# Final RMS norm: folding the right half's sum into the left square pass and resplitting the last row block between the vector and scalar engines

A Trainium2 kernel in raw Bass, reviewed for correctness before it was run.

## The reference

~~~python
import jax, jax.numpy as jnp
from jax import lax
import numpy as np
D_MODEL = 1024
BATCH = 1
SEQ = 512
DEPTH = 2
CHUNK = 64
N_MIXERS = 2
FOX_HEADS = 16
FOX_HEAD_DIM = D_MODEL // FOX_HEADS
FOX_Q_BLOCK = 128
FOX_IN = 3 * D_MODEL + FOX_HEADS
GLA_HEADS = 4
GLA_KEY_DIM = D_MODEL // 2
GLA_VAL_DIM = D_MODEL
GLA_DK = GLA_KEY_DIM // GLA_HEADS
GLA_DV = GLA_VAL_DIM // GLA_HEADS
GLA_GATE_RANK = 16
GLA_GATE_TAU = 16.0
GLA_IN = 2 * GLA_KEY_DIM + GLA_VAL_DIM + GLA_GATE_RANK + GLA_VAL_DIM
D_FF = 4 * D_MODEL
EPS = 1e-6
N_FOX_LAYERS = (DEPTH + 1) // 2
N_GLA_LAYERS = DEPTH // 2
kernel_name = 'fox_gla_hybrid_trunk'
def rms_norm(x, g):
    xf = x.astype(jnp.float32)
    y = xf * lax.rsqrt(jnp.mean(xf * xf, axis=-1, keepdims=True) + EPS)
    return (y * g.astype(jnp.float32)).astype(x.dtype)
def fox_mixer(h, w_in, b_f, w_out):
    B, S, _ = h.shape
    H, HD, QB = FOX_HEADS, FOX_HEAD_DIM, FOX_Q_BLOCK
    proj = h @ w_in
    q, k, v, f_logit = jnp.split(proj, [D_MODEL, 2 * D_MODEL, 3 * D_MODEL], axis=-1)
    q = q.reshape(B, S, H, HD)
    k = k.reshape(B, S, H, HD)
    v = v.reshape(B, S, H, HD)
    log_f = jax.nn.log_sigmoid((f_logit + b_f).astype(jnp.float32))
    c = jnp.cumsum(log_f, axis=1).transpose(0, 2, 1)
    nqb = S // QB
    q_blocks = q.reshape(B, nqb, QB, H, HD).transpose(1, 0, 3, 2, 4)
    cq_blocks = c.reshape(B, H, nqb, QB).transpose(2, 0, 1, 3)
    t_blocks = jnp.arange(S).reshape(nqb, QB)
    k_pos = jnp.arange(S)
    scale = HD ** -0.5
    def block(args):
        qb, cqb, tb = args
        logits = jnp.einsum('bhqd,bshd->bhqs', qb, k).astype(jnp.float32) * scale
        logits = logits + cqb[..., :, None] - c[:, :, None, :]
        mask = k_pos[None, :] <= tb[:, None]
        logits = jnp.where(mask, logits, -jnp.inf)
        p = jax.nn.softmax(logits, axis=-1)
        return jnp.einsum('bhqs,bshd->bqhd', p.astype(v.dtype), v)
    o = lax.map(block, (q_blocks, cq_blocks, t_blocks))
    o = o.transpose(1, 0, 2, 3, 4).reshape(B, S, D_MODEL)
    return o @ w_out
def gla_mixer(h, w_in, w_gate_up, b_gate, g_norm, w_out):
    B, S, _ = h.shape
    H, DK, DV, C = GLA_HEADS, GLA_DK, GLA_DV, CHUNK
    n = S // C
    proj = h @ w_in
    splits = [GLA_KEY_DIM, 2 * GLA_KEY_DIM, 2 * GLA_KEY_DIM + GLA_VAL_DIM,
              2 * GLA_KEY_DIM + GLA_VAL_DIM + GLA_GATE_RANK]
    q, k, v, z_lr, r = jnp.split(proj, splits, axis=-1)
    g = jax.nn.log_sigmoid((z_lr @ w_gate_up + b_gate).astype(jnp.float32)) / GLA_GATE_TAU
    def to_chunks(t, d):
        return t.astype(jnp.float32).reshape(B, n, C, H, d).transpose(1, 0, 3, 2, 4)
    qc = to_chunks(q, DK) * (DK ** -0.5)
    kc = to_chunks(k, DK)
    vc = to_chunks(v, DV)
    bc = jnp.cumsum(to_chunks(g, DK), axis=3)
    causal = jnp.tril(jnp.ones((C, C), dtype=bool))
    def step(state, inp):
        qj, kj, vj, bj = inp
        diff = bj[:, :, :, None, :] - bj[:, :, None, :, :]
        decay = jnp.exp(jnp.where(causal[:, :, None], diff, -jnp.inf))
        attn = jnp.einsum('bhtk,bhsk,bhtsk->bhts', qj, kj, decay)
        o = jnp.einsum('bhts,bhsv->bhtv', attn, vj) + \
            jnp.einsum('bhtk,bhkv->bhtv', qj * jnp.exp(bj), state)
        b_last = bj[:, :, -1, :]
        k_dec = kj * jnp.exp(b_last[:, :, None, :] - bj)
        state = state * jnp.exp(b_last)[..., None] + jnp.einsum('bhsk,bhsv->bhkv', k_dec, vj)
        return state, o
    state0 = jnp.zeros((B, H, DK, DV), jnp.float32)
    _, o = lax.scan(step, state0, (qc, kc, vc, bc))
    o = o.transpose(1, 0, 3, 2, 4).reshape(B, S, H, DV)
    o = o * lax.rsqrt(jnp.mean(o * o, axis=-1, keepdims=True) + EPS) * g_norm.astype(jnp.float32)
    o = o * jax.nn.silu(r.astype(jnp.float32)).reshape(B, S, H, DV)
    return o.reshape(B, S, D_MODEL).astype(h.dtype) @ w_out
def sqrelu_mlp(h, w_up, w_down):
    return jnp.square(jax.nn.relu(h @ w_up)) @ w_down
def setup_inputs(seed: int = 0) -> dict:
    key = jax.random.key(seed)
    ks = jax.random.split(key, 14)
    D = D_MODEL
    nrm = jax.random.normal
    x = nrm(ks[0], (BATCH, SEQ, D), jnp.float32)
    fox_w_in = nrm(ks[1], (N_FOX_LAYERS, D, FOX_IN), jnp.float32) * D ** -0.5
    fox_b_f = jax.random.uniform(ks[2], (N_FOX_LAYERS, FOX_HEADS), jnp.float32, 0.0, 3.0)
    fox_w_out = nrm(ks[3], (N_FOX_LAYERS, D, D), jnp.float32) * D ** -0.5
    gla_w_in = nrm(ks[4], (N_GLA_LAYERS, D, GLA_IN), jnp.float32) * D ** -0.5
    gla_w_gate_up = nrm(ks[5], (N_GLA_LAYERS, GLA_GATE_RANK, GLA_KEY_DIM), jnp.float32) * GLA_GATE_RANK ** -0.5
    gla_b_gate = 0.1 * nrm(ks[6], (N_GLA_LAYERS, GLA_KEY_DIM), jnp.float32)
    gla_norm_g = 1.0 + 0.05 * nrm(ks[7], (N_GLA_LAYERS, GLA_DV), jnp.float32)
    gla_w_out = nrm(ks[8], (N_GLA_LAYERS, GLA_VAL_DIM, D), jnp.float32) * GLA_VAL_DIM ** -0.5
    mlp_w_up = nrm(ks[9], (DEPTH, D, D_FF), jnp.float32) * D ** -0.5
    mlp_w_down = nrm(ks[10], (DEPTH, D_FF, D), jnp.float32) * D_FF ** -0.5
    norm_mix_g = 1.0 + 0.05 * nrm(ks[11], (DEPTH, D), jnp.float32)
    norm_mlp_g = 1.0 + 0.05 * nrm(ks[12], (DEPTH, D), jnp.float32)
    norm_final_g = 1.0 + 0.05 * nrm(ks[13], (D,), jnp.float32)
    return {'x': x, 'fox_w_in': fox_w_in, 'fox_b_f': fox_b_f, 'fox_w_out': fox_w_out,
            'gla_w_in': gla_w_in, 'gla_w_gate_up': gla_w_gate_up, 'gla_b_gate': gla_b_gate,
            'gla_norm_g': gla_norm_g, 'gla_w_out': gla_w_out,
            'mlp_w_up': mlp_w_up, 'mlp_w_down': mlp_w_down,
            'norm_mix_g': norm_mix_g, 'norm_mlp_g': norm_mlp_g, 'norm_final_g': norm_final_g}
def reference(x, fox_w_in, fox_b_f, fox_w_out, gla_w_in, gla_w_gate_up, gla_b_gate,
              gla_norm_g, gla_w_out, mlp_w_up, mlp_w_down, norm_mix_g, norm_mlp_g,
              norm_final_g):
    h = x
    for i in range(DEPTH):
        j = i // N_MIXERS
        hn = rms_norm(h, norm_mix_g[i])
        if i % N_MIXERS == 0:
            h = h + fox_mixer(hn, fox_w_in[j], fox_b_f[j], fox_w_out[j])
        else:
            h = h + gla_mixer(hn, gla_w_in[j], gla_w_gate_up[j], gla_b_gate[j],
                              gla_norm_g[j], gla_w_out[j])
        h = h + sqrelu_mlp(rms_norm(h, norm_mlp_g[i]), mlp_w_up[i], mlp_w_down[i])
    return rms_norm(h, norm_final_g)
_drawn_inputs = setup_inputs
def setup_inputs(seed=0):
    import zlib
    import numpy as np
    out = dict(_drawn_inputs(seed))
    spreads = {}
    factors = {'gla_b_gate': 2.983, 'gla_norm_g': 3.142}
    for name, (base, spread) in spreads.items():
        noise = np.random.default_rng([zlib.crc32(name.encode()), seed]).standard_normal(out[name].shape)
        drawn = base * np.exp(spread * noise) if base else spread * noise
        out[name] = __import__('jax').numpy.asarray(drawn.astype(out[name].dtype))
    for name, factor in factors.items():
        out[name] = (out[name] * factor).astype(out[name].dtype)
    return out
~~~

## The kernel before

This version passed the check below.

Parts that the change does not touch are left out, as marked.

~~~python
from contextlib import ExitStack
import concourse.bass as bass
from concourse import mybir
F32 = mybir.dt.float32
F32R = mybir.dt.float32r
BF16 = mybir.dt.bfloat16
I32 = mybir.dt.int32
U8 = mybir.dt.uint8
ALU = mybir.AluOpType
ACT = mybir.ActivationFunctionType
ds = bass.ds
P = 128
S = 512
TB = S // P
D = 1024
KT = D // P
EPS = 1e-6
LO_ROW, GATE_ROWS = 32, 48
Z_LO_ROW, UP_LO_ROW = 64, 96
DFF = 4 * D
FOX_H = 16
FOX_HD = D // FOX_H
PAIRS = FOX_H // 2
GLA_H = 4
GLA_K = D // 2
DK = GLA_K // GLA_H
DV = D // GLA_H
RANK = 16
TAU = 16.0
ROOT_D = 32.0
ROOT_DV = 16.0
assert ROOT_D ** 2 == D and ROOT_DV ** 2 == DV
LEVELS = 7
HALF = P // 2
SCALINGS = 2 * LEVELS - 1
KEYS = (P, 72, 96, 112, 120, 124, 126, 128)
MASKED = 1e30
FAR = 3e38
TRI = P * TB * (TB + 1) // 2
OFF = [P * t * (t + 1) // 2 for t in range(TB)]
SCORES = ((3, 2, 0), (2, 3, 0), (1, 4, 0), (0, 4, 2 * P))
PIECES = (tuple((t, 0, t * P) for t in range(4)),
          tuple((t, 1, (t - 1) * P) for t in range(1, 4)) + ((3, 3, 3 * P),),
          tuple((t, 2, (t - 2) * P) for t in range(2, 4)))
WIDTH = (512, 512, 256)
LEVEL_BANK = (0, 1)
QK_BANK = (0, 6)
GAIN = (0, 2, 1, 3)
SLOTS = 4
UNIT = 2048
V_U = ((0, 1), (3, 4))
QK_U = (2, 5, 6, 7, 8, 9, 10, 11)
V_BANKS = ((0, 1, 2, 3), (5, 6, 7, 1))
FOX_OUT_U = 12
MLP0_U = FOX_OUT_U + 4
GROUPS = DFF // D
WINO_UNITS = 11
U0, U1, U2, U3, W11, T1, T2, W22, T3, W21, T4 = range(WINO_UNITS)
HI_SLOT = (0, 1, 3, 1, 2, 0, 1, 2, 0, 1, 2)
STAGE = (0, 1, 2, 0, 3, 3, 3, 0, 1, 2, 3)
LEFT_FOR = (W21 - WINO_UNITS, T4 - WINO_UNITS, U0, U2, T4 - WINO_UNITS, U1, W11, T1, T2, W22, T3)
WINO_LOADS = ((U0, 0, T3 - WINO_UNITS), (U1, 1, T3 - WINO_UNITS), (U2, 2, T4 - WINO_UNITS),
              (W11, 3, T4 - WINO_UNITS), (U3, 0, U0), (T3, 1, U1), (W21, 2, U2), (W22, 0, U3))
LOADS_PER_SLOT = (3, 2, 2, 1)
A_R1, A_S2, A_S3, A_S4, A_12, A_22, A_11, A_21 = range(8)
PRODUCTS = ((W11, A_11, 4), (T1, A_R1, 6), (T2, A_S2, 4), (W22, A_S4, 6), (T3, A_S3, 4), (W21, A_12, 2), (T4, A_22, 4))
SUMS = ((0, 0, 1), (2, 1, 1), (0, 1, -1), (0, 1, 1), (2, 1, -1), (0, 0, 1), (2, 0, 1))
HB = 2 * P
GLA_U = MLP0_U + GROUPS * WINO_UNITS
GLA_OUT_U = GLA_U + 3 * GLA_H
MLP1_U = GLA_OUT_U + 4
UNITS = MLP1_U + GROUPS * WINO_UNITS
GQK_U = (GLA_U, GLA_U + 4, GLA_U + 6, GLA_U + 9)
GV_U = ((GLA_U + 1, GLA_U + 2), (GLA_U + 7, GLA_U + 8))
GR_U = (GLA_U + 3, GLA_U + 5, GLA_U + 10, GLA_U + 11)
OUT_EARLY = 6
FOX_SLOT = (0, 1, 2, 3, 0, 1, 0, 1, 2, 0, 1, 2, 0, 1, 2, 3)
HEIR_OF = {4: 0, 5: 1, 6: 4, 7: 5, 8: 2, 9: 6, 10: 7, 11: 8, 12: 9, 13: 10, 14: 11, 15: 3}
LEFT_BY = {4: 1, 5: 2, 6: 5, 7: 6, 8: 5, 9: 7, 10: 8, 11: 9, 12: 10, 13: 11, 14: 12, 15: 4,
           GLA_U + 5: GLA_U + 3, GLA_U + 11: GLA_U + 9}
HALVES_OF = {1: ((7, 0),), 2: ((7, 1),), 3: ((8, 0),), 4: ((8, 1),), 5: ((9, 0),), 6: ((9, 1),), 7: ((10, 0),),
             8: ((10, 1),), 9: ((11, 0),), 10: ((11, 1),), 11: ((12, 0), (12, 1)), 12: ((13, 0), (13, 1)),
             13: ((14, 0),), 14: ((14, 1),)}
LOADS_AFTER = {0: (6, 8, 7), 4: (9,), 6: (10,), 8: (11,), 10: (12,), 12: (13,), 14: (14,)}
MOVES = 6
RUN_UP = 40
LAST_WHOLE = FOX_H - 4
HALVED = (7, 8, 9, 10, 11, 12, 13, 14)
# ... lines 89 to 116 left out
FOX_ADDS = 0
MLP0_ADDS = FOX_ADDS + 8
WINO_ADDS = 2 * len(PRODUCTS)
MLP_ADDS = WINO_ADDS * GROUPS
GLA_ADDS = MLP0_ADDS + MLP_ADDS
MLP1_ADDS = GLA_ADDS + 8
ADDS = MLP1_ADDS + MLP_ADDS
U_PARTS = 5
U_LAYER = U_PARTS * GROUPS
ORDER = (tuple(range(KT)), tuple(range(KT)), (4, 5, 6, 7, 0, 1, 2, 3), tuple(range(KT)))
MIDDLE_BANK = (2, 3, 6, 7, 0, 1, 6, 7)
# ... lines 128 to 139 left out
def fox_gla_trunk(nc, x, fox_w_in, fox_b_f, fox_w_out, gla_w_in, gla_w_gate_up, gla_b_gate,
# ... lines 141 to 151 left out
    with ExitStack() as ctx:
        ends = {}
        def sb(name, shape, dt=F32, at=ctx):
            tile = at.enter_context(nc.sbuf_tensor(name, shape, dt))
# ... lines 156 to 159 left out
        def sem(name):
            return ctx.enter_context(nc.semaphore(name))
# ... lines 162 to 238 left out
        bank = [ctx.enter_context(nc.psum_tensor(f"bank{i}", [P, S], F32)) for i in range(8)]
# ... lines 240 to 246 left out
        first_loaded = [sem(f"first_loaded{k}") for k in range(KT // 2)]
        first_hi_made, first_lo_made = sem("first_hi_made"), sem("first_lo_made")
        w_hi_made, w_lo_made, w_begun = sem("w_hi_made"), sem("w_lo_made"), sem("w_begun")
        gate_hi_made, gate_lo_made, f_summed = sem("gate_hi_made"), sem("gate_lo_made"), sem("f_summed")
        pool_step, ident_made, fox_consts_made, causal_made, warmed = (
            sem("pool_step"), sem("ident_made"), sem("fox_consts_made"), sem("causal_made"), sem("warmed"))
        gla_filled, xor_filled, xor_made, xor_cut, masks_made = (
            sem("gla_filled"), sem("xor_filled"), sem("xor_made"), sem("xor_cut"), sem("masks_made"))
        levels_zeroed = sem("levels_zeroed")
        ones_made, pair_made, pair_hi_made, pair_lo_made = (
            sem("ones_made"), sem("pair_made"), sem("pair_hi_made"), sem("pair_lo_made"))
        dve_step, act_step = sem("dve_step"), sem("act_step")
        squared, right_squared, squares_summed = sem("squared"), sem("right_squared"), sem("squares_summed")
        hn_left_made, hn_right_made, hn_turned, hT_hi_made, hT_lo_made = (
            sem("hn_left_made"), sem("hn_right_made"), sem("hn_turned"), sem("hT_hi_made"), sem("hT_lo_made"))
        rstd_made, right_scaled, y_left, y_right = (
            sem("rstd_made"), sem("right_scaled"), sem("y_left"), sem("y_right"))
        mlp_scale_made, h_turned = sem("mlp_scale_made"), sem("h_turned")
        added, sum_done = sem("added"), sem("sum_done")
        t_made, s_made = sem("t_made"), sem("s_made")
        up_done, relu_made, u_made, u_hi_made, u_lo_made = (
            sem("up_done"), sem("relu_made"), sem("u_made"), sem("u_hi_made"), sem("u_lo_made"))
        f_done, f_abs, f_ln, c_made = sem("f_done"), sem("f_abs"), sem("f_ln"), sem("c_made")
        v_done, v_hi_made, v_lo_made = sem("v_done"), sem("v_hi_made"), sem("v_lo_made")
        qk_done, qk_hi_made, qk_lo_made, qk_moved = (
            sem("qk_done"), sem("qk_hi_made"), sem("qk_lo_made"), sem("qk_moved"))
        scores_done, least_made, exp_made, rinv_made = (
            sem("scores_done"), sem("least_made"), sem("exp_made"), sem("rinv_made"))
        probs_act, probs_dve = sem("probs_act"), sem("probs_dve")
        probs_turned, pT_hi_made, pT_lo_made = sem("probs_turned"), sem("pT_hi_made"), sem("pT_lo_made")
        o_done, o_hi_made, o_lo_made = sem("o_done"), sem("o_hi_made"), sem("o_lo_made")
        z_done, z_scaled, z_hi_made, z_lo_made = sem("z_done"), sem("z_scaled"), sem("z_hi_made"), sem("z_lo_made")
# ... lines 279 to 302 left out
        def fp(ap):
            return ap.bitcast(F32)
        def flat(ap):
            return ap.rearrange("p c n -> p (c n)")
        probs, pT_hi, pT_lo = w_stage[:, 3, 0:TRI], w_hi[:, 3, 0:TRI], w_lo[:, 3, 0:TRI]
        vo_by_head = vo[:].rearrange("p i (j f d) -> p i j f d", j=TB, f=4)
        def v_part(half, j, lo):
            part = vo_by_head[:, 1 + 4 * half:5 + 4 * half, j, :, :]
            return part[:, :, 1:3, :] if lo else part[:, :, 0:4:3, :]
        def o_part(head, lo):
            first = head % 2 * FOX_HD
            return vo[first:first + FOX_HD, head // 2, lo * S:(lo + 1) * S]
        o_hi, o_lo = vo[:, 0:PAIRS, 0:S], vo[:, 0:PAIRS, S:2 * S]
        causal = gate_w[:].rearrange("p g k n -> p (g k n)").bitcast(BF16)
        fgain = w_stage[:, 0, 0:D]
        xor, other = (gate_w[:, j, :, :].rearrange("p k n -> p (k n)").bitcast(I32) for j in range(2))
        def u_parts(lo, j, first, last):
            three, slot = ((u_hi3, w_hi), (u_lo3, w_lo))[lo]
            return three[:, j, first * HB:last * HB] if j < 3 else slot[:, 3, first * HB:last * HB]
        def raw_parts(j, first, last):
            return u_raw[:, j % 2, first * HB:last * HB]
        glog, rstd_wide, attnT = o_all[:, :, 0:S], o_all[:, :, 3 * DV:3 * DV + P], o_all[:, :, 3 * DV + P:D]
        gup_raw, z_raw = gk, gq[0:GATE_ROWS, :]
        attn_hi, attn_lo = (ap[:, 0:S].rearrange("p (c n) -> p c n", c=TB) for ap in (pair_hi, pair_lo))
        def silu_of(a):
            return o_all[:, :, 2 * DV:3 * DV] if a < 2 else gb[:, 0:2, :].rearrange("p a (t n) -> p (a t) n", t=2)
        def by_block(ap):
            return ap.rearrange("p (c n) -> p c n", c=TB)
        def halves(ap, half):
            two = ap.rearrange("p (n two s) -> p n two s", two=2, s=half)
            return two[:, :, 0, :], two[:, :, 1, :]
# ... lines 334 to 344 left out
        def _(sp):
# ... lines 346 to 381 left out
            def move_qk(h):
# ... lines 383 to 389 left out
                sp.dma_start(fp(keys[0:FOX_HD, :, par, :]),
                             fp(qk_hi[k, :]).unsqueeze(1).to_broadcast([FOX_HD, 2, S])).then_inc(qk_moved, 16)
                if h == 0:
                    sp.wait_ge(c_made, 2)
# ... lines 394 to 426 left out
                    sp.dma_start(to[:, :, DK:2 * DK], gla_in_d[:, :, GLA_K + a * DK:GLA_K + (a + 1) * DK]).then_inc(
                        w_loaded[stage_of(c)], 16)
                elif c in GR_U:
                    first = 2 * GLA_K + D + RANK + GR_U.index(c) * DV
                    load(0, 0, c, cols(w_stage, stage_of(c), DV), gla_in_d[:, :, first:first + DV])
                else:
                    pair = 0 if c in GV_U[0] else 1
                    load(0, 0, c, *rows_of(gla_in_d, GV_U[pair].index(c) * (KT // 2), 2 * GLA_K + pair * S, stage_of(c)))
            load_rows(0, 0, GLA_OUT_U, gla_out_d, 0)
            load_mlp(1, MLP1_U)
            for t in range(TB - 1):
                sp.wait_ge(y_right, t + 1)
                sp.wait_ge(y_left, t + 1)
                sp.dma_start(out_d[t], hn[:, t, :]).then_inc(out_stored, 16)
            sp.wait_ge(y_left, TB)
            sp.dma_start(out_d[TB - 1][:, 0:S], hn[:, TB - 1, 0:S]).then_inc(out_stored, 16)
            sp.wait_ge(out_stored, 16 * (TB + 1))
        @block.gpsimd
        def _(pool):
            mine = Steps(pool, pool_step)
            step = mine.then
            def select(ap, op, value, base, pattern, mult=1):
                return pool.affine_select(out=ap, in_=ap, compare_op=op, fill=value, base=base,
                                          pattern=pattern, channel_multiplier=mult)
            def rsqrt(to, squares, more, columns):
                to = to[:, columns]
                step(pool.tensor_tensor(to, squares[:, columns], more[:, columns], ALU.add))
                return pool.tensor_tensor(to, to, minus_half[:, columns], ALU.pow)
            def mlp_norm(layer, n):
                pool.wait_ge(squared, n * 2 * TB + TB)
                step(pool.tensor_tensor(ss[:, 0, :], ss[:, 0, :], ss[:, 1, :], ALU.add))
                step(pool.tensor_tensor(ss[:, 0, :], ss[:, 0, :], mean_eps[:], ALU.add))
                step(pool.tensor_tensor(mlp_scale[:], ss[:, 0, :], minus_one[:], ALU.pow))
                pool.tensor_tensor(mlp_minus[:], mlp_scale[:], minus_one[:], ALU.mult).then_inc(mlp_scale_made, 1)
            def gla_norm():
                pool.wait_ge(squared, 5 * TB)
                step(pool.tensor_tensor(ss[:, 0, :], ss[:, 0, :], ss[:, 1, :], ALU.add))
                step(pool.tensor_tensor(ss[:, 0, :], ss[:, 0, :], mean_eps[:], ALU.add))
                step(pool.tensor_tensor(rstd[:], ss[:, 0, :], minus_half[:], ALU.pow))
                pool.tensor_tensor(only[:], ident[:].unsqueeze(1).to_broadcast([P, TB, P]),
                                   rstd[:].unsqueeze(2).to_broadcast([P, TB, P]), ALU.mult).then_inc(only_made, 1)
                pool.tensor_tensor(half_rstd, rstd[:], one_half[:], ALU.mult).then_inc(grstd_made, 1)
            def norm(n):
                if n:
                    pool.wait_ge(squared, n * 2 * TB)
                    step(pool.tensor_tensor(ss[:, 1, :], ss[:, 1, :], sum_eps[:], ALU.add))
                for t in range(TB):
                    if n or t < 2:
                        pool.wait_ge(squared, n * 2 * TB + t + 1)
                        made = rsqrt(rstd, ss[:, 0, :] if n else ss[:, 1, :], ss[:, 1, :] if n else sum_eps, slice(t, t + 1))
                    else:
                        pool.wait_ge(squares_summed, t - 1)
                        made = pool.tensor_tensor(rstd[:, t:t + 1], ss[:, 1, t:t + 1], minus_half[:, t:t + 1], ALU.pow)
                    made.then_inc(rstd_made, 1)
            step(pool.memset(ident[:], 0.0))
            step(pool.memset(minus_half[:], -0.5))
            step(pool.memset(minus_one[:], -1.0))
            step(pool.memset(mean_eps[:], EPS))
            step(pool.memset(sum_eps[:], EPS * D))
            step(pool.memset(one_half[:], 0.5))
            select(ident[:], ALU.not_equal, 1.0, 0, [[-1, P]]).then_inc(ident_made, 1)
            norm(0)
            step(pool.memset(qk_scale[:], 1.0))
            pool.memset(qk_scale[0:FOX_HD, :], -FOX_HD ** -0.5).then_inc(fox_consts_made, 1)
            pool.memset(fp(qb[FOX_HD:FOX_HD + 2, :, :]), 1.0).then_inc(fox_consts_made, 1)
# ... lines 492 to 525 left out
        def _(act):
# ... lines 527 to 530 left out
            act.wait_ge(ident_made, 1)
            act.activation(warm, ident[:, 0:1], ACT.Square).then_inc(warmed, 1)
            def split_hi(i, per, c):
                slot, stage = slot_of(c), stage_of(c)
# ... lines 535 to 540 left out
                if c == FOX_OUT_U + 3:
                    act.wait_ge(o_done, FOX_H)
                act.activation(w_hi[:, slot, :], w_stage[:, stage, :], ACT.Copy).then_inc(w_hi_made, 1)
            def wino_hi(layer, g, unit):
                c = (MLP0_U, MLP1_U)[layer]
# ... lines 546 to 548 left out
                else:
                    count, per, slot = wino_loaded(layer, unit)
                    act.wait_ge(w_loaded[slot], g * (16 * per) + 16 * count)
                act.activation(w_hi[:, HI_SLOT[unit], :], w_stage[:, STAGE[unit], :], ACT.Copy).then_inc(w_hi_made, 1)
            def first_up_hi(layer):
                c = (MLP0_U, MLP1_U)[layer]
                act.wait_ge(w_loaded[0], 16 * wino_loaded(layer, U0)[0])
                act.wait_ge(w_begun, c + LEFT_FOR[U0] + 1)
                act.activation(w_hi[:, 0, :], w_stage[:, 0, :], ACT.Copy).then_inc(w_hi_made, 1)
            def split_hi_half(c, half):
                slot = slot_of(c)
# ... lines 560 to 562 left out
                    if c in LEFT_BY:
                        act.wait_ge(w_begun, LEFT_BY[c] + 1)
                act.activation(w_hi[:, slot, part], w_stage[:, slot, part],
                               ACT.Copy).then_inc(w_hi_made if half else w_hi_half, 1)
            def turned_norm(k):
                act.wait_ge(hn_turned, k + 1)
                act.activation(hT_hi[:, k, :], bank[hn_bank(k)][:], ACT.Copy,
                               scale=gain[:, GAIN[0], k:k + 1]).then_inc(hT_hi_made, 1)
            def first_hi(k):
                act.wait_ge(first_loaded[k], 16)
                part = slice(k * S, (k + 1) * S)
                act.activation(w_hi[:, 0, part], w_stage[:, 0, part],
                               ACT.Copy).then_inc(first_hi_made if k < KT // 2 - 1 else w_hi_made, 1)
            def last_square(half, t):
                act.wait_ge(added, ADDS - WINO_ADDS + (7 if half else 11) + t)
                part = slice(half * S, (half + 1) * S)
                act.activation(hn[:, t, part], h[:, t, part], ACT.Square,
                               accum_out=ss[:, half, t:t + 1]).then_inc(squared, 1)
            def last_norm():
                def right(t):
                    act.wait_ge(right_scaled, t + 1)
                    act.wait_ge(rstd_made, TB + t + 1)
                    act.activation(hn[:, t, S:D], hn[:, t, S:D], ACT.Copy, scale=rstd[:, t:t + 1]).then_inc(y_right, 1)
                for t in range(TB):
                    last_square(0, t)
                    if t == 1:
                        right(0)
                    if t:
                        right(t)
                act.wait_ge(y_right, TB)
                act.dma_start(out_d[TB - 1][:, S:D], hn[:, TB - 1, S:D]).then_inc(out_stored, 16)
            def late_squares(n, adds, half):
                for t in range(TB):
                    if n != 2:
                        act.wait_ge(added, adds - 2 * TB + TB * half + t + 1)
                    else:
                        act.wait_ge(added, adds - WINO_ADDS + (7 if half else 11) + t)
                    part = slice(half * S, (half + 1) * S)
                    junk = ((qa, ka), (qb, kb))[half][t // 2][:, t % 2, :] if n == 1 else hn[:, t, part]
                    act.activation(junk, h[:, t, part], ACT.Square, scale=1.0 / ROOT_D,
                                   accum_out=ss[:, half, t:t + 1]).then_inc(squared, 1)
            def late_hi(n):
                for i, k in enumerate(ORDER[n]):
                    act.wait_ge(h_turned, (n - 1) * KT + i + 1)
                    act.activation(hT_hi[:, k, :], bank[turn_bank(n, k)][:], ACT.Copy,
                                   scale=gain[:, GAIN[n], k:k + 1]).then_inc(hT_hi_made, 1)
            def late_norm(n, adds):
                late_squares(n, adds, 0)
# ... lines 611 to 615 left out
            def mlp(layer, c):
                tiles, parts = layer * 8 * GROUPS, layer * U_LAYER
                def raw(g, t):
# ... lines 619 to 623 left out
                    act.wait_ge(relu_made, g * 8 + (tiles + t + 1))
                    act.activation(to, to, ACT.Square).then_inc(u_made, 1)
                def hi(g, j, first, last, of_sums):
                    if of_sums:
                        act.wait_ge(s_made, g * 4 + (layer * 4 * GROUPS + j + 1))
                    else:
                        act.wait_ge(u_made, g * 8 + (tiles + 2 * j + 2))
                    act.activation(u_parts(0, j, first, last), raw_parts(j, first, last), ACT.Copy).then_inc(u_hi_made, 1)
                act.wait_ge(squared, (3 + 4 * layer) * TB)
                def wino(g, last=False):
                    wino_hi(layer, g, U1)
# ... lines 635 to 653 left out
                    if last and layer:
                        act.wait_ge(w_lo_made, g * WINO_UNITS + (c + W22 + 1))
                        act.dma_start(fgain, norm_final_g.partition_broadcast(P)).then_inc(fgain_loaded, 16)
                    wino_hi(layer, g, W21)
                    wino_hi(layer, g, T4)
                with act.Fori(0, GROUPS - 1) as g:
# ... lines 660 to 662 left out
                    act.wait_ge(w_begun, g * WINO_UNITS + (c + WINO_UNITS + LEFT_FOR[U0] + 1))
                    act.activation(w_hi[:, HI_SLOT[U0], :], w_stage[:, STAGE[U0], :], ACT.Copy).then_inc(w_hi_made, 1)
                wino(GROUPS - 1, True)
                if layer == 0:
# ... lines 667 to 670 left out
                else:
                    act.wait_ge(fgain_loaded, 16)
                    act.activation(fgain, fgain, ACT.Copy, scale=ROOT_D).then_inc(fgain_scaled, 1)
                    for t in range(TB):
                        last_square(1, t)
            for t in range(TB):
                part, to = (slice(0, D), ss[:, 1, t:t + 1]) if t < 2 else (slice(0, S), ss[:, 0, t:t + 1])
                act.wait_ge(x_loaded[t], 16)
                act.activation(hn[:, t, part], h[:, t, part], ACT.Square, accum_out=to).then_inc(squared, 1)
            act.wait_ge(gain_turned, 1)
            act.activation(gain[:].rearrange("p n k -> p (n k)"), bank[1][:, 0:4 * KT], ACT.Copy).then_inc(gain_made, 1)
            act.wait_ge(gain_made, 1)
            first_hi(0)
# ... lines 684 to 699 left out
            act.wait_ge(gate_w_loaded, 32)
            act.activation(gate_hi, gate_w[:], ACT.Copy).then_inc(gate_hi_made, 1)
            split_hi(0, 0, 2)
            def keep_v(half):
                for j, b in enumerate(V_BANKS[half]):
                    act.wait_ge(v_done, half * TB + j + 1)
                    act.activation(v_part(half, j, 0), bank[b][:].rearrange("p (i a d) -> p i a d", i=4, a=2),
                                   ACT.Copy).then_inc(v_hi_made, 1)
            def keep_qk(h):
                act.wait_ge(qk_done, h + 1)
                if h:
                    act.wait_ge(qk_moved, h * MOVES * 16)
                else:
                    act.wait_ge(fox_consts_made, 2)
                act.activation(qk_hi[:], bank[qk_bank(h)][:], ACT.Copy, scale=qk_scale[:, 0:1]).then_inc(qk_hi_made, 1)
            def exps(h):
                for m, (t, b, first) in enumerate(SCORES):
# ... lines 717 to 719 left out
                    act.activation(part, part, ACT.Exp, scale=-1.0, bias=least[:, t:t + 1],
                                   accum_out=rsum[:, t:t + 1]).then_inc(exp_made, 1)
            def normalise(h):
                act.wait_ge(rinv_made, h + 1)
                for t in (1, 0):
                    part = probs[:, OFF[t]:OFF[t] + (t + 1) * P]
                    act.activation(part, part, ACT.Copy, scale=rinv[:, t:t + 1]).then_inc(probs_act, 1)
            def keep_pT(h):
                for m, w in enumerate(WIDTH):
# ... lines 729 to 731 left out
                    act.activation(pT_hi[:, m * 512:m * 512 + w], bank[turn_banks(h)[m]][:, 0:w],
                                   ACT.Copy).then_inc(pT_hi_made, 1)
            def keep_o(h):
                act.wait_ge(o_done, h + 1)
                rows = slice(h % 2 * FOX_HD, (h % 2 + 1) * FOX_HD)
                act.activation(o_part(h, 0), bank[1][rows, :], ACT.Copy).then_inc(o_hi_made, 1)
            split_hi(0, 0, 3)
            keep_v(0)
# ... lines 740 to 777 left out
            act.wait_ge(wide_done, 1)
            act.activation(rstd_wide, by_block(bank[2][:]), ACT.Copy).then_inc(wide_copied, 1)
            act.wait_ge(gup_loaded, 96)
            act.activation(gup[:], gup_raw[:], ACT.Copy).then_inc(gup_hi_made, 1)
            split_hi(0, 0, GR_U[0])
            act.wait_ge(gla_filled, 3)
            act.wait_ge(z_scaled, 1)
            act.activation(zT[0:GATE_ROWS, :], z_raw, ACT.Copy).then_inc(z_hi_made, 1)
            act.activation(zT[UP_LO_ROW:UP_LO_ROW + RANK, :], z_raw[0:RANK, :], ACT.Copy).then_inc(z_hi_made, 1)
            for a in range(GLA_H):
                act.wait_ge(gate_done, a + 1)
# ... lines 789 to 793 left out
            def keep_v(pair, t):
# ... lines 795 to 798 left out
                act.activation(gv[:, t, :], bank[gv_bank(pair, t)][:], ACT.Copy,
                               scale=rstd[:, t:t + 1]).then_inc(gv_copied, 1)
            def decays(a, lv):
                act.wait_ge(diff_made, a * LEVELS + lv)
                act.activation(decay[:, lv % 2, :], decay[:, lv % 2, :], ACT.Exp, scale=1.0 / TAU).then_inc(decay_made, 1)
            def decays_last(a):
                act.wait_ge(diff_made, (a + 1) * LEVELS)
                act.activation(decay[:, LEVELS % 2, 0:S // 2], decay[:, LEVELS % 2, 0:S // 2], ACT.Exp,
                               scale=1.0 / TAU).then_inc(decay_made, 1)
            def keep_pair(a, lv):
                act.wait_ge(pair_made, 2 * a + (lv > 0) + 1)
# ... lines 810 to 815 left out
                first, w = (S // 2, S // 2) if lv else (0, S)
                act.activation(pair_hi[:, 0:w], decay[:, lv % 2, first:first + w], ACT.Copy).then_inc(pair_hi_made, 1)
            def since_rounded(a):
                act.wait_ge(qsince_made, a + 1)
                act.wait_ge(level_done, a * (LEVELS + 1) + LEVELS)
                act.activation(since_hi[:], since[:, 1:TB, :], ACT.Copy).then_inc(since_hi_made, 1)
            def state_rounded(a):
                act.wait_ge(state_made, (a + 1) * (TB - 1))
                act.wait_ge(level_done, a * (LEVELS + 1) + LEVELS)
                act.activation(state_hi[:], state[:], ACT.Copy).then_inc(state_hi_made, 1)
            def attn_rounded(a):
                act.wait_ge(level_kept, (a + 1) * (LEVELS + 1))
                act.activation(attn_hi, attnT, ACT.Copy).then_inc(attn_hi_made, 1)
            def tanhs(a, ts=range(TB)):
                act.wait_ge(grstd_made, 1)
                if a % 2:
                    act.wait_ge(go_made, a * TB)
                for t in ts:
                    act.wait_ge(r_done, a * 2 + t // 2 + 1)
                    act.activation(silu_of(a)[:, t, :], bank[4 + t // 2][:, t % 2 * DV:(t % 2 + 1) * DV], ACT.Tanh,
                                   scale=half_rstd[:, t:t + 1]).then_inc(tanh_made, 1)
            def turn_tail(a):
                act.wait_ge(tail_turned, a + 1)
# ... lines 839 to 1538 left out
        def _(dve):
# ... lines 1540 to 1545 left out
            def wino_lo(layer, g, unit):
# ... lines 1547 to 1549 left out
                to, at = HI_SLOT[unit], STAGE[unit]
                dve.tensor_tensor(w_lo[:, to, :], w_stage[:, at, :], fp(w_hi[:, to, :]), ALU.subtract).then_inc(w_lo_made, 1)
            def wino_sum(layer, g, unit):
                c = (MLP0_U, MLP1_U)[layer]
# ... lines 1554 to 1560 left out
                else:
                    dve.wait_ge(t_made, g * 4 + (layer * 4 * GROUPS + 1))
                dve.tensor_tensor(w_stage[:, to, :], w_stage[:, to, :], w_stage[:, other, :], ALU.add).then_inc(t_made, 1)
            def split_lo_half(c, half):
                slot = slot_of(c)
# ... lines 1566 to 1572 left out
            def first_norm(t, half):
                dve.wait_ge(rstd_made, t + 1)
                part = slice(half * S, (half + 1) * S)
                dve.tensor_scalar(hn[:, t, part], h[:, t, part], rstd[:, t:t + 1], ROOT_D, ALU.mult,
                                  ALU.mult).then_inc(hn_right_made if half else hn_left_made, 1)
            def right_square(t):
                dve.wait_ge(x_loaded[t], 16)
                dve.scalar_tensor_tensor(out=hn[:, t, S:D], in0=h[:, t, S:D], scalar=1.0, in1=h[:, t, S:D], op0=ALU.mult,
                                         op1=ALU.mult, accum_out=ss[:, 1, t:t + 1]).then_inc(right_squared, 1)
            def sum_squares(t):
                dve.wait_ge(squared, t + 1)
                dve.wait_ge(right_squared, t - 1)
                dve.scalar_tensor_tensor(out=ss[:, 1, t:t + 1], in0=ss[:, 1, t:t + 1], scalar=EPS * D,
                                         in1=ss[:, 0, t:t + 1], op0=ALU.add, op1=ALU.add).then_inc(squares_summed, 1)
            def scale_right(t):
                dve.wait_ge(fgain_scaled, 1)
                dve.wait_ge(squared, 7 * TB + t + 1)
                dve.tensor_tensor(hn[:, t, S:D], h[:, t, S:D], fgain[:, S:D], ALU.mult).then_inc(right_scaled, 1)
            def left(t):
                dve.wait_ge(rstd_made, TB + t + 1)
                dve.scalar_tensor_tensor(out=hn[:, t, 0:S], in0=h[:, t, 0:S], scalar=rstd[:, t:t + 1],
                                         in1=fgain[:, 0:S], op0=ALU.mult, op1=ALU.mult).then_inc(y_left, 1)
            def norm_lo(k):
                dve.wait_ge(hT_hi_made, k + 1)
                dve.scalar_tensor_tensor(out=hT_lo[:, k, :], in0=bank[hn_bank(k)][:], scalar=gain[:, GAIN[0], k:k + 1],
                                         in1=fp(hT_hi[:, k, :]), op0=ALU.mult, op1=ALU.subtract).then_inc(hT_lo_made, 1)
            def first_lo(k):
                if k < KT // 2 - 1:
                    dve.wait_ge(first_hi_made, k + 1)
                else:
                    dve.wait_ge(w_hi_made, 1)
                part = slice(k * S, (k + 1) * S)
                dve.tensor_tensor(w_lo[:, 0, part], w_stage[:, 0, part], fp(w_hi[:, 0, part]),
                                  ALU.subtract).then_inc(first_lo_made if k < KT // 2 - 1 else w_lo_made, 1)
            def late_lo(n, places):
                for i in places:
                    k = ORDER[n][i]
                    dve.wait_ge(hT_hi_made, n * KT + i + 1)
# ... lines 1611 to 1613 left out
            def add(half, t, count, early):
                dve.wait_ge(sum_done, count)
                to = h[:, t, half * S:(half + 1) * S]
                dve.tensor_tensor(to, bank[sum_bank(half, t, early)][:], to, ALU.add).then_inc(added, 1)
            def add_slots(c, adds, n, layer):
                for j in range(4):
# ... lines 1620 to 1628 left out
            def mlp(layer, c, adds):
# ... lines 1630 to 1641 left out
                def collect(g, n, ts=range(2)):
                    first, half, sign = SUMS[n]
                    if n == 3:
                        dve.wait_ge(added, g * WINO_ADDS + (adds + 6))
                    for t in ts:
                        dve.wait_ge(sum_done, g * WINO_ADDS + (adds + 2 * n + t + 1))
                        to = h[:, first + t, half * S:(half + 1) * S]
                        scale = (mlp_scale if sign > 0 else mlp_minus)[:, first + t:first + t + 1]
                        dve.scalar_tensor_tensor(out=to, in0=bank[PRODUCTS[n][2] + t][:], scalar=scale, in1=to,
                                                 op0=ALU.mult, op1=ALU.add).then_inc(added, 1)
                def wino(g, last=False):
                    wino_lo(layer, g, U1)
# ... lines 1654 to 1686 left out
                        split_lo(0, 0, GLA_U)
                    else:
                        for t in range(TB):
                            scale_right(t)
                    collect(g, 5)
                    if last and layer == 0:
                        late_lo(2, range(KT // 2))
                    elif last:
                        left(0)
                        left(1)
                    collect(g, 6)
                    if last and layer == 0:
                        late_lo(2, range(KT // 2, KT))
                    elif last:
                        left(2)
                        left(3)
                with dve.Fori(0, GROUPS - 1) as g:
                    mine.enter(g, 8)
                    wino(g)
                mine.leave(GROUPS - 1)
                wino(GROUPS - 1, True)
            def make_masks():
                dve.wait_ge(xor_filled, 2)
                dve.tensor_tensor(xor, xor, other, ALU.bitwise_xor).then_inc(xor_made, 1)
                dve.wait_ge(xor_cut, 1)
                for lv in range(1, LEVELS + 1):
                    half = P >> lv
                    mine.then(dve.tensor_scalar(ge[:], xor, float(half), None, ALU.is_ge))
                    dve.scalar_tensor_tensor(out=masks[:, lv - 1, :], in0=xor, scalar=float(2 * half), in1=ge[:],
                                             op0=ALU.is_lt, op1=ALU.mult).then_inc(masks_made, 1)
                    dve.wait_ge(masks_made, lv)
# ... lines 1718 to 1749 left out
            def minima(h):
                if h == 0:
                    dve.wait_ge(causal_made, 1)
                for m, (t, b, first) in enumerate(SCORES):
                    dve.wait_ge(scores_done, h * 3 + min(m, 2) + 1)
                    w = (t + 1) * P
                    dve.tensor_tensor_reduce(out=probs[:, OFF[t]:OFF[t] + w], in0=bank[b][:, first:first + w],
                                             in1=causal[:, S - w:S], scale=1.0, scalar=FAR, op0=ALU.add, op1=ALU.min,
                                             accum_out=least[:, t:t + 1]).then_inc(least_made, 1)
            def normalise(h):
                dve.wait_ge(exp_made, h * TB + TB)
# ... lines 1761 to 1846 left out
            def differences(a, lv):
# ... lines 1848 to 1855 left out
                middle = left[:, :, half - 1:half].to_broadcast([P, S // (2 * half), half])
                dve.tensor_tensor(to_left, middle, left, ALU.subtract).then_inc(half_diff, 1)
                dve.tensor_tensor(to_right, right, middle, ALU.subtract).then_inc(diff_made, 1)
            def last_differences(a):
                dve.wait_ge(ql_made, a * SCALINGS + 2 * (LEVELS - 2))
                left, right = halves(gb[:, a, :], 1)
                to = decay[:, LEVELS % 2, 0:S // 2].rearrange("p (n s) -> p n s", s=1)
                dve.tensor_tensor(to, right, left, ALU.subtract).then_inc(diff_made, 1)
            def last_decayed(a):
                dve.wait_ge(decay_made, (a + 1) * LEVELS)
# ... lines 1866 to 1910 left out
            def keep_through(a):
                dve.wait_ge(since_exp, a + 1)
                dve.tensor_copy(through[:].unsqueeze(2), since[:, :, P - 1:P]).then_inc(through_made, 1)
            def v_residual(pair, t):
                dve.wait_ge(gv_copied, pair * TB + t + 1)
# ... lines 1916 to 2140 left out
_INS = ['x', 'fox_w_in', 'fox_b_f', 'fox_w_out', 'gla_w_in', 'gla_w_gate_up', 'gla_b_gate', 'gla_norm_g',
        'gla_w_out', 'mlp_w_up', 'mlp_w_down', 'norm_mix_g', 'norm_mlp_g', 'norm_final_g']
_OUTS = [((1, S, D), 'float32')]
def kernel(**inputs):
# ... lines 2145 to 2150 left out
    for name in _INS:
        a = _np.ascontiguousarray(inputs[name])
        arrays[f"in_{name}_dram"] = a
        args.append(nc.dram_tensor(f"in_{name}_dram", a.shape, _mybir.dt.from_np(a.dtype), kind="ExternalInput").ap())
    for i, (shape, dtype) in enumerate(_OUTS):
        dt = _mybir.dt.from_np(_np.dtype(dtype))
        args.append(nc.dram_tensor(f"out_{i}_dram", shape, dt, kind="ExternalOutput").ap())
# ... lines 2158 to 2162 left out
~~~

## The change

The change shortens the tail of the kernel after the last MLP sum. GpSimd takes the root of the right half's sum of squares plus epsilon and puts it in the spent column `h[:, :, S]`. A single ScalarE Square over `S+1` columns then accumulates the whole row's sum, so each `rstd` needs one `pow` instead of an add and a `pow`. For the last row block, VectorE applies the gain before `rstd` is known, then scales columns `0:CUT` in one pass, while ScalarE scales and stores the shorter remainder.

~~~diff
--- before.py
+++ after.py
@@ -258,10 +258,11 @@
         dve_step, act_step = sem("dve_step"), sem("act_step")
         squared, right_squared, squares_summed = sem("squared"), sem("right_squared"), sem("squares_summed")
         hn_left_made, hn_right_made, hn_turned, hT_hi_made, hT_lo_made = (
             sem("hn_left_made"), sem("hn_right_made"), sem("hn_turned"), sem("hT_hi_made"), sem("hT_lo_made"))
-        rstd_made, right_scaled, y_left, y_right = (
-            sem("rstd_made"), sem("right_scaled"), sem("y_left"), sem("y_right"))
+        rstd_made, right_scaled, right_root_made, left_scaled, y_left, y_right = (
+            sem("rstd_made"), sem("right_scaled"), sem("right_root_made"), sem("left_scaled"), sem("y_left"),
+            sem("y_right"))
         mlp_scale_made, h_turned = sem("mlp_scale_made"), sem("h_turned")
         added, sum_done = sem("added"), sem("sum_done")
         t_made, s_made = sem("t_made"), sem("s_made")
         up_done, relu_made, u_made, u_hi_made, u_lo_made = (
@@ -314,8 +315,11 @@
             return vo[first:first + FOX_HD, head // 2, lo * S:(lo + 1) * S]
         o_hi, o_lo = vo[:, 0:PAIRS, 0:S], vo[:, 0:PAIRS, S:2 * S]
         causal = gate_w[:].rearrange("p g k n -> p (g k n)").bitcast(BF16)
         fgain = w_stage[:, 0, 0:D]
+        right_root = h[:, :, S:S + 1]
+        spent = w_stage[:, 1, 0:S + 1]
+        CUT = S + P
         xor, other = (gate_w[:, j, :, :].rearrange("p k n -> p (k n)").bitcast(I32) for j in range(2))
         def u_parts(lo, j, first, last):
             three, slot = ((u_hi3, w_hi), (u_lo3, w_lo))[lo]
             return three[:, j, first * HB:last * HB] if j < 3 else slot[:, 3, first * HB:last * HB]
@@ -438,9 +442,9 @@
                 sp.wait_ge(y_right, t + 1)
                 sp.wait_ge(y_left, t + 1)
                 sp.dma_start(out_d[t], hn[:, t, :]).then_inc(out_stored, 16)
             sp.wait_ge(y_left, TB)
-            sp.dma_start(out_d[TB - 1][:, 0:S], hn[:, TB - 1, 0:S]).then_inc(out_stored, 16)
+            sp.dma_start(out_d[TB - 1][:, 0:CUT], hn[:, TB - 1, 0:CUT]).then_inc(out_stored, 16)
             sp.wait_ge(out_stored, 16 * (TB + 1))
         @block.gpsimd
         def _(pool):
             mine = Steps(pool, pool_step)
@@ -469,12 +473,18 @@
             def norm(n):
                 if n:
                     pool.wait_ge(squared, n * 2 * TB)
                     step(pool.tensor_tensor(ss[:, 1, :], ss[:, 1, :], sum_eps[:], ALU.add))
+                    pool.wait_ge(right_scaled, TB)
+                    pool.tensor_tensor(right_root, ss[:, 1, :].unsqueeze(2), one_half[:].unsqueeze(2),
+                                       ALU.pow).then_inc(right_root_made, 1)
                 for t in range(TB):
-                    if n or t < 2:
+                    if n:
                         pool.wait_ge(squared, n * 2 * TB + t + 1)
-                        made = rsqrt(rstd, ss[:, 0, :] if n else ss[:, 1, :], ss[:, 1, :] if n else sum_eps, slice(t, t + 1))
+                        made = pool.tensor_tensor(rstd[:, t:t + 1], ss[:, 0, t:t + 1], minus_half[:, t:t + 1], ALU.pow)
+                    elif t < 2:
+                        pool.wait_ge(squared, t + 1)
+                        made = rsqrt(rstd, ss[:, 1, :], sum_eps, slice(t, t + 1))
                     else:
                         pool.wait_ge(squares_summed, t - 1)
                         made = pool.tensor_tensor(rstd[:, t:t + 1], ss[:, 1, t:t + 1], minus_half[:, t:t + 1], ALU.pow)
                     made.then_inc(rstd_made, 1)
@@ -574,24 +584,29 @@
                 act.activation(w_hi[:, 0, part], w_stage[:, 0, part],
                                ACT.Copy).then_inc(first_hi_made if k < KT // 2 - 1 else w_hi_made, 1)
             def last_square(half, t):
                 act.wait_ge(added, ADDS - WINO_ADDS + (7 if half else 11) + t)
-                part = slice(half * S, (half + 1) * S)
-                act.activation(hn[:, t, part], h[:, t, part], ACT.Square,
-                               accum_out=ss[:, half, t:t + 1]).then_inc(squared, 1)
+                if half:
+                    act.activation(hn[:, t, S:D], h[:, t, S:D], ACT.Square,
+                                   accum_out=ss[:, 1, t:t + 1]).then_inc(squared, 1)
+                else:
+                    act.wait_ge(right_root_made, 1)
+                    act.activation(spent, h[:, t, 0:S + 1], ACT.Square,
+                                   accum_out=ss[:, 0, t:t + 1]).then_inc(squared, 1)
             def last_norm():
                 def right(t):
                     act.wait_ge(right_scaled, t + 1)
                     act.wait_ge(rstd_made, TB + t + 1)
-                    act.activation(hn[:, t, S:D], hn[:, t, S:D], ACT.Copy, scale=rstd[:, t:t + 1]).then_inc(y_right, 1)
+                    part = slice(S if t < TB - 1 else CUT, D)
+                    act.activation(hn[:, t, part], hn[:, t, part], ACT.Copy, scale=rstd[:, t:t + 1]).then_inc(y_right, 1)
                 for t in range(TB):
                     last_square(0, t)
                     if t == 1:
                         right(0)
                     if t:
                         right(t)
                 act.wait_ge(y_right, TB)
-                act.dma_start(out_d[TB - 1][:, S:D], hn[:, TB - 1, S:D]).then_inc(out_stored, 16)
+                act.dma_start(out_d[TB - 1][:, CUT:D], hn[:, TB - 1, CUT:D]).then_inc(out_stored, 16)
             def late_squares(n, adds, half):
                 for t in range(TB):
                     if n != 2:
                         act.wait_ge(added, adds - 2 * TB + TB * half + t + 1)
@@ -1591,8 +1606,16 @@
             def left(t):
                 dve.wait_ge(rstd_made, TB + t + 1)
                 dve.scalar_tensor_tensor(out=hn[:, t, 0:S], in0=h[:, t, 0:S], scalar=rstd[:, t:t + 1],
                                          in1=fgain[:, 0:S], op0=ALU.mult, op1=ALU.mult).then_inc(y_left, 1)
+            def last_left(t):
+                dve.wait_ge(added, ADDS)
+                dve.tensor_tensor(hn[:, t, 0:S], h[:, t, 0:S], fgain[:, 0:S], ALU.mult).then_inc(left_scaled, 1)
+                dve.wait_ge(left_scaled, 1)
+                dve.wait_ge(right_scaled, TB)
+                dve.wait_ge(rstd_made, TB + t + 1)
+                dve.tensor_scalar(hn[:, t, 0:CUT], hn[:, t, 0:CUT], rstd[:, t:t + 1], 1.0, ALU.mult,
+                                  ALU.mult).then_inc(y_left, 1)
             def norm_lo(k):
                 dve.wait_ge(hT_hi_made, k + 1)
                 dve.scalar_tensor_tensor(out=hT_lo[:, k, :], in0=bank[hn_bank(k)][:], scalar=gain[:, GAIN[0], k:k + 1],
                                          in1=fp(hT_hi[:, k, :]), op0=ALU.mult, op1=ALU.subtract).then_inc(hT_lo_made, 1)
@@ -1698,9 +1721,9 @@
                     if last and layer == 0:
                         late_lo(2, range(KT // 2, KT))
                     elif last:
                         left(2)
-                        left(3)
+                        last_left(3)
                 with dve.Fori(0, GROUPS - 1) as g:
                     mine.enter(g, 8)
                     wino(g)
                 mine.leave(GROUPS - 1)
~~~

## The check

The check is the build for the chip, then a run in the instruction-level simulator with its race detector on. The run must end, and the outputs must be finite and agree with the reference within bounds. The ways it can end:

A. it passes
B. a data race: two accesses to the same memory (SBUF, PSUM or DRAM) that nothing orders, a PSUM bank conflict among them
C. a semaphore race: a wait that different increments can meet, or an increment or clear that is not ordered with a wait and can change what the wait sees
D. deadlock or hang: instructions wait on each other for ever, whether the build finds the cycle, the simulator stops, or the run times out
E. NaN or inf turns up in an output or on the way
F. wrong values: finite, but they differ from the reference by more than the check allows
G. a read of memory that was never written or still holds another tile's data, or an access out of bounds
H. the build refuses the kernel: no space, an operand or instruction that the hardware rules do not allow, or a check of the builder such as low-precision accumulation
I. the chip stops the program with an error

## The review, before the run

**Algebra.** `right_root` holds sqrt(ss1 + EPS·D). Squaring it in column S and adding the left squares gives sum(h²) + EPS·D. `pow` −0.5 and the gain already scaled by `ROOT_D` then give the reference norm. The round trip through the root costs only fp32 rounding.

**`h[:, :, S]` overwritten.** The earlier readers are the right squares and `scale_right`. GpSimd waits for `squared` at 8·TB = 32, which is 28 from earlier norms plus 4 right squares, and for `right_scaled` at TB. The last right-half adds of the four row blocks are numbers 7 to 10 of the last group, so they precede those squares. `left` and `last_left` read only `0:S`. Safe.

**`ss` and `rstd`.** The epsilon add is wrapped in `step`, so the root reads finished data. `rstd` for block t waits for `squared` at 33+t. `rstd_made` still rises by four. Safe.

**Deadlock.** Right squares lead to `right_scaled`, then `right_root_made`, left squares, `rstd_made`, and finally `left` and `right`. DVE runs all four `scale_right` calls before `collect(5)`. No cycle.

**`last_left(3)`.** `added >= ADDS` covers its read of `h`. `left_scaled` and `right_scaled` cover both parts of `hn[:, 3, 0:CUT]`. ScalarE touches only `CUT:D`, so the halves are disjoint. DVE's earlier `scale_right` wait on `squared` orders the new write to `hn[:, 3, 0:S]` after the old junk squares.

**Stores.** `y_left` and `y_right` each reach 4. The stores give three whole blocks plus two pieces, which is 16·5 and matches `16 * (TB + 1)`.

**Shapes and space.** Operands of the root are all [P, TB, 1]. `spent` takes 513 of 2048 columns. There is no new SBUF, only two more semaphores.

**`spent` against the weights.** `w_stage[:, 1]` last held T3. Its high and low splits feed the T3 product, whose `sum_done` precedes `collect(4)`, adds 9 and 10. ScalarE waits for add 11 or later. `fgain` is in stage 0. Safe across engines.

**`spent` against itself.** This place deserves the least trust. The old code wrote each left square to its own `hn[:, t, part]`. Now all four write the same bytes, `spent = w_stage[:, 1, 0:S + 1]`. The loop in `last_norm` gives this order:
- t=0: wait for `added` 11 of the last group, write `spent`.
- t=1: wait for `added` 12, write `spent`, then `right(0)` and `right(1)`.
- t=2: write `spent`, then `right(2)`; t=3 follows.

`right(1)` waits for `rstd_made` at TB+2, which needs the t=1 square, so writes 1→2 are ordered. `right(2)` orders 2→3 in the same way.

Nothing orders 0→1. Add 12 comes from DVE, which does not wait for the t=0 square. `right_root_made >= 1` was already met before t=0. `right(0)`, the call that would wait on the t=0 square, comes after the t=1 write.

Only ScalarE program order remains. The Trainium skill's ScalarE page, "ScalarE: Activation LUTs", says back-to-back ACTIVATEs overlap by about 93 ns. Values would be unharmed because nothing reads `spent`, but a detector that asks for a completion wait would report a write-write race.

The surrounding code treats such pairs as needing a wait or separate space. `late_squares` spreads its junk over `qa`, `ka`, `qb` and `kb` by t. `step(pool.memset(qk_scale[:], 1.0))` precedes an overlapping memset. `make_masks` waits on `masks_made` each level before reusing `ge`. What remains open is whether the detector accepts in-order writes of one engine.

Chances: A 0.42, B 0.50, C 0.02, D 0.01, E 0.01, F 0.01, G 0.01, H 0.02, I 0.00.

Forecast: B

## The result

The version failed with a data race.

~~~text
RaceCondition: Single-core race (core 0)
WRITE(w_stage) without proper synchronization with prior op WRITE(w_stage) which is Activation instruction #688, but this WRITE is only synchronized with Activation instructions through #687.
Prior Instruction I-2021 : ACT Activation wait:S[right_root_made]>=1 out=[dt.float32@w_stage_set+2048:[[8192, 128], [1, 513]], dt.float32@ss_set:[[8, 128], [1, 1]]] in=[dt.float32@h_set:[[4096, 128], [1, 513]], 0, 1, 0] func=ActivationFunctionType.Square  update:S[squared]++1
Current Instruction I-2024 : ACT Activation wait:S[right_root_made]>=1 out=[dt.float32@w_stage_set+2048:[[8192, 128], [1, 513]], dt.float32@ss_set+1:[[8, 128], [1, 1]]] in=[dt.float32@h_set+1024:[[4096, 128], [1, 513]], 0, 1, 0] func=ActivationFunctionType.Square  update:S[squared]++1
~~~

## The repair

A later version passed the same check. Against the failing version:

~~~diff
--- before.py
+++ after.py
@@ -311,19 +311,18 @@
             part = vo_by_head[:, 1 + 4 * half:5 + 4 * half, j, :, :]
             return part[:, :, 1:3, :] if lo else part[:, :, 0:4:3, :]
         def o_part(head, lo):
             first = head % 2 * FOX_HD
             return vo[first:first + FOX_HD, head // 2, lo * S:(lo + 1) * S]
         o_hi, o_lo = vo[:, 0:PAIRS, 0:S], vo[:, 0:PAIRS, S:2 * S]
         causal = gate_w[:].rearrange("p g k n -> p (g k n)").bitcast(BF16)
         fgain = w_stage[:, 0, 0:D]
         right_root = h[:, :, S:S + 1]
-        spent = w_stage[:, 1, 0:S + 1]
         CUT = S + P
         xor, other = (gate_w[:, j, :, :].rearrange("p k n -> p (k n)").bitcast(I32) for j in range(2))
         def u_parts(lo, j, first, last):
             three, slot = ((u_hi3, w_hi), (u_lo3, w_lo))[lo]
             return three[:, j, first * HB:last * HB] if j < 3 else slot[:, 3, first * HB:last * HB]
         def raw_parts(j, first, last):
             return u_raw[:, j % 2, first * HB:last * HB]
         glog, rstd_wide, attnT = o_all[:, :, 0:S], o_all[:, :, 3 * DV:3 * DV + P], o_all[:, :, 3 * DV + P:D]
         gup_raw, z_raw = gk, gq[0:GATE_ROWS, :]
@@ -584,18 +583,19 @@
                 act.activation(w_hi[:, 0, part], w_stage[:, 0, part],
                                ACT.Copy).then_inc(first_hi_made if k < KT // 2 - 1 else w_hi_made, 1)
             def last_square(half, t):
                 act.wait_ge(added, ADDS - WINO_ADDS + (7 if half else 11) + t)
                 if half:
                     act.activation(hn[:, t, S:D], h[:, t, S:D], ACT.Square,
                                    accum_out=ss[:, 1, t:t + 1]).then_inc(squared, 1)
                 else:
                     act.wait_ge(right_root_made, 1)
+                    spent = w_stage[:, 1 + t // 2, t % 2 * D:t % 2 * D + S + 1]
                     act.activation(spent, h[:, t, 0:S + 1], ACT.Square,
                                    accum_out=ss[:, 0, t:t + 1]).then_inc(squared, 1)
             def last_norm():
                 def right(t):
                     act.wait_ge(right_scaled, t + 1)
                     act.wait_ge(rstd_made, TB + t + 1)
                     part = slice(S if t < TB - 1 else CUT, D)
                     act.activation(hn[:, t, part], hn[:, t, part], ACT.Copy, scale=rstd[:, t:t + 1]).then_inc(y_right, 1)
                 for t in range(TB):
~~~

## Which parts matter

Each of these was run through the same check:

- only the part of the repair at lines 593 to 593 (from `act.activation(spent, h[:, t, 0:S + 1], ACT.Square,`) of the failing version: passed the check

## Why

The change gave all four left squares one shared scratch output, `spent = w_stage[:, 1, 0:S + 1]`. `last_square(0, t)` writes it through `act.activation(spent, h[:, t, 0:S + 1], ACT.Square,`. The version before wrote each square to its own `hn[:, t, part]`, so no two of them shared bytes.

The tool's two instructions can be placed by their operands. Both write `w_stage_set+2048` for 513 elements. The prior one accumulates into `ss_set` and reads `h_set`, which is t=0. The current one accumulates into `ss_set+1` and reads `h_set+1024`, which is t=1.

`last_norm` calls `last_square(0, t)` first in each trip, and `right(0)` only once t is 1. The t=0 square is therefore followed directly by the t=1 waits and the t=1 square. Those waits are these:
- `added` at 12 of the last group comes from VectorE, in `collect(5)`. That add does not wait for the t=0 square.
- `right_root_made` at 1 was already met before the t=0 square. GpSimd raises it after `squared` reaches 32, which covers the four right squares and no left one.

So the t=1 write is ordered after ScalarE work up to the right squares, but not after the t=0 write. This matches "only synchronized with Activation instructions through #687" against a prior write numbered #688. That #687 is the fourth right square is an inference, since the message does not name it. The issue order of these two ScalarE writes is not taken as completion.

The later pairs look ordered. `right(1)` waits for `rstd_made` at TB + 2, which GpSimd raises only after `squared` reaches 34, the t=1 square. `right(2)` does the same for t=2. No run confirms this, because the tool stopped at the first race.

The line of the repair that removes the fault is `spent = w_stage[:, 1 + t // 2, t % 2 * D:t % 2 * D + S + 1]`, inserted in `last_square`. It gives t=0 columns 0 to 512 of slot 1 and t=1 columns 1024 to 1536 of slot 1. It gives t=2 and t=3 the same two ranges of slot 2. The four ranges are disjoint, so no write-write pair among the four left squares is left to order. This is a cure, and it adds no wait.

Using slot 2 is sound by the tables. Its last weight unit in `STAGE` is W21, the sixth product. The t=2 square waits for add 13 of the group, the first add of the seventh product.

Deleting the outer `spent = w_stage[:, 1, 0:S + 1]` is tidying, because the local name shadows it. The run of the part at line 593 alone passed and confirms this.

If the later pairs are ordered as argued, moving only t=1 to another range would be enough (not run). A wait on `squared` at 33 before the t=1 write would also order the pair, at the cost of stalling ScalarE there (not run).

## On a chip

Most likely only the checker objects: in the code shown nothing reads `spent`, and the sums go to separate columns `ss[:, 0, t:t + 1]`, so the order of the two writes changes no result. The Trainium skill's page "ScalarE: Activation LUTs" says back-to-back ACTIVATEs overlap by about 93 ns, so the overlap itself is possible, but no chip run is shown.

## The review in hindsight

The review forecast B and named the exact pair of writes. The step that decided it was to list what the t=1 square waits for and test each wait against the t=0 square: "Nothing orders 0→1." It saw that the `added` count comes from VectorE, that `right_root_made` was already met, and that `right(0)` comes after the t=1 write in code order.

It also checked the other pairs instead of condemning the whole buffer, and showed how `right(1)` and `right(2)` order them. It left open whether the detector accepts in-order writes of one engine, and used the kernel's own habits as evidence: junk spread by t in `late_squares`, and `step` before an overlapping memset. The result settles that question against the change. No real flaw shows in the argument.

## What to carry to other kernels

When a change redirects throwaway outputs into one shared scratch, check every consecutive pair of writes to it, even on one engine and even if nobody reads the data. The race detector here asked for a semaphore chain from the earlier write's completion to the later one, and a wait already met before the first write gives none. Where free space exists, a separate range per trip removes the pair without adding a wait, but each new range must itself be checked against its earlier readers and writers.
